# A change to a kernel

A Trainium2 kernel in raw Bass. Each change is traced through the code before it is run; then its result is given, and at the end why.

## The inputs

From the reference program:

~~~python
D_MODEL = 1024
BATCH = 1
SEQ = 512
DEPTH = 2
GRID_W = 64
CTX_LEN = 256
EPS = 1e-6
LN_EPS = 64e-5
MIX_W = D_MODEL
CHUNK = 128
A_GROUPS = 4
A_WIDTH = MIX_W // 2
A_GDIM = A_WIDTH // A_GROUPS
B_HEAD = 64
B_WIDTH = MIX_W // 2
B_HEADS = B_WIDTH // B_HEAD
DECAY_LORA = 64
AAA_LORA = 64
GATE_LORA = 128
C_WIDTH = MIX_W
C_HEADS = 4
C_HEAD = C_WIDTH // C_HEADS
QKV_BLOCK = 4
C_CHUNK = 128
D_FF = 2816
N_EVEN = (DEPTH + 1) // 2
N_ODD = DEPTH // 2
AB_IN = 2 * A_WIDTH + 3 * B_WIDTH + 2 * DECAY_LORA + 2 * AAA_LORA + GATE_LORA
C_IN = 2 * C_WIDTH + 4 * C_HEADS
_first_inputs = first_inputs
_narrow_inputs = first_inputs
DN_HEADS = 4
DN_DK = 128
DN_DV = 128
DN_QK = DN_HEADS * DN_DK
DN_V = DN_HEADS * DN_DV
DN_CONV = 5
CHUNK_2 = 64
N_DIR = 2
CF_WIDTH = 512
CF_CONV = 31
N_BRANCH = 2
D_IN = sum(SIZES)
_drawn_inputs = setup_inputs
def setup_inputs(seed=0):
    out = dict(first_inputs(seed))
    for name, value in second_inputs(seed + 1).items():
        if name != "x":
            out[name + "_2"] = value
    return out
def setup_inputs(seed=0):
    import zlib
    import numpy as np
    out = dict(_drawn_inputs(seed))
    spreads = {}
    factors = {'dn_norm_w_2': 3.445,
     'cf_conv_b_2': 8.0,
     'cf_ln_w_2': 5.789,
     'cf_ln_b_2': 8.0,
     'gate_b_2': 8.0}
    for name, (base, spread) in spreads.items():
        noise = np.random.default_rng([zlib.crc32(name.encode()), seed]).standard_normal(out[name].shape)
        drawn = base * np.exp(spread * noise) if base else spread * noise
        out[name] = __import__('jax').numpy.asarray(drawn.astype(out[name].dtype))
    for name, factor in factors.items():
        out[name] = (out[name] * factor).astype(out[name].dtype)
    return out
~~~

## The kernel

This version passes the check below. Parts that the changes do not touch are left out, as marked.

~~~python
from contextlib import ExitStack, contextmanager
import math
import concourse.bass as bass
from concourse import mybir
F32 = mybir.dt.float32
ALU = mybir.AluOpType
ACT = mybir.ActivationFunctionType
AX = mybir.AxisListType.X
P = 128
D = 1024
KD = D // P
CTX, LAT = 256, 512
T = CTX + LAT
# ... lines 14 to 17 left out
RC = 64
# ... lines 19 to 21 left out
SLOTS = 4
ROWS, COLS = 8, 64
VECTORS = [("c", 16), ("ada_b", 96), ("mix_pre", 16), ("mix_post", 16), ("ffn_pre", 16), ("ffn_post", 16),
# ... lines 25 to 44 left out
        for lv in range(6):
# ... lines 46 to 49 left out
    return np.concatenate([np.asarray(x, np.float32) for x in parts], 1)
# ... lines 51 to 63 left out
        for lv in range(7):
# ... lines 65 to 67 left out
    return np.concatenate([np.asarray(x, np.float32) for x in parts], 1)
# ... lines 69 to 76 left out
class Signal:
    def __init__(self, sem):
        self.sem = sem
# ... lines 80 to 82 left out
        if who.turn is None or self not in who.per:
            return k
        return who.turn * who.per[self] + k
    def skip(self, who, n):
        self.seen[who.name] = self.seen.get(who.name, 0) + n
class Engine:
    def __init__(self, name, e):
        self.name, self.e, self.turn, self.per = name, e, None, {}
        self.items = 0
        self.also = {}
        self.tiles = 0
    def wait_ge(self, sig, n=1):
        self.e.wait_ge(sig.sem, sig.due(self, n))
    @contextmanager
    def repeat(self, n, per):
        if n == 1:
            yield 0
            return
        with self.e.Fori(0, n) as i:
            before = {s: s.seen.get(self.name, 0) for s in SIGNALS}
            self.turn, self.per = i, per
            yield i
            self.turn = None
        for s in SIGNALS:
            got = s.seen.get(self.name, 0) - before[s]
            assert got == per.get(s, 0), (self.name, s.label, got, per.get(s, 0))
            s.seen[self.name] = before[s] + got * n
# ... lines 110 to 113 left out
def build(nc, A, out, ctx):
    SIGNALS.clear()
    V, S, G, M = nc.vector, nc.scalar, nc.gpsimd, nc.tensor
# ... lines 117 to 125 left out
    ring = [sb(f"ring{i}", 8 * P) for i in range(SLOTS)]
    vec = sb("vec", NVEC)
    gen = sb("gen", NGC)
    mods = sb("mods", 2 * 96)
    modv = sb("modv", 6 * KD * 2)
    small = sb("small", 256)
    xT = x_all[:, :].rearrange("p (k t) -> p k t", k=KD)
    hT = h_all[:, :].rearrange("p (k t) -> p k t", k=KD)
    ones, ident, halves, ident64 = gen[:, 0:P], gen[:, P:2 * P], gen[:, 2 * P:3 * P], gen[:, 3 * P:3 * P + 64]
    ARENA = (nc.sbuf_bytes_remaining - 512) // 4
    arena = sb("arena", ARENA)
    psum = [ctx.enter_context(nc.psum_tensor(f"bank{i}", [P, 512], F32)) for i in range(8)]
    class Room:
        def __init__(self, at=0, end=ARENA, where=arena):
# ... lines 140 to 144 left out
    def cols(name, at=0, n=1):
        return vec[:, COL[name] + at:COL[name] + at + n]
# ... lines 147 to 150 left out
    landed = [signal(f"block_landed{i}") for i in range(SLOTS)]
    item_done = signal("block_used")
# ... lines 153 to 162 left out
    dve_step = signal("dve_step")
# ... lines 164 to 166 left out
    made_act = signal("act_made")
    prod = signal("product_ready")
    prod_act = signal("product_ready_act")
    to_act = signal("dve_to_act")
# ... lines 171 to 176 left out
    def link(e, step, ins):
        ins.then_inc(step.sem, 1)
        e.wait_ge(step)
    def loaded(e, n):
        e.e.wait_ge(extra_in.sem, 16 * n)
    def phase(e):
        if e.name != "sp":
            e.e.drain().then_inc(phase_done.sem, 1)
        e.wait_ge(phase_done, 4)
    def weights_sp(sp, w, n, width):
        def one(src, slot):
            sp.wait_ge(item_done)
            sp.e.dma_start(ring[slot][:, 0:width], src).then_inc(landed[slot].sem, 16)
        turns = n // SLOTS if n >= 2 * SLOTS else 0
        if turns:
            with sp.repeat(turns, {item_done: SLOTS}) as i:
                for j in range(SLOTS):
                    one(w[bass.ds(i * SLOTS + j, 1)].rearrange("a p n -> (a p) n"), (sp.items + j) % SLOTS)
        for j in range(turns * SLOTS, n):
            one(w[j], (sp.items + j) % SLOTS)
        sp.items += n
    def product_pe(pe, n, rhs, segs, parts=(8,), loop=True):
        def one(tile, item):
            pe.wait_ge(tile_read)
            done = 0
            for b, nk in enumerate(parts):
                slot = (item + b) % SLOTS
                pe.wait_ge(landed[slot], 16)
# ... lines 205 to 209 left out
                ins.then_inc(item_done.sem, 1)
        per = len(parts)
        turns = n // 4 if loop and n >= 8 else 0
        if turns:
            counts = {landed[i]: 16 * per for i in range(SLOTS)}
# ... lines 215 to 220 left out
        pe.items += n * per
        pe.tiles += n
    def tiles_act(act, n, evict, per=1, loop=True):
        def one(i, j):
            act.wait_ge(item_done, per)
            evict(i, (act.tiles + j) % 2).then_inc(tile_read.sem, 1)
        turns = n // 4 if loop and n >= 8 else 0
        if turns:
            with act.repeat(turns, {item_done: 4 * per, **act.also}) as t:
# ... lines 230 to 234 left out
    rtN = arena[:, 0:T]
    def rms_act(act, src, scratch, n, segs, rt):
        lo, hi = segs[0][0], segs[-1][0] + segs[-1][1]
        for k in range(n):
            S.activation(scratch(k)[:, lo:hi], src(k)[:, lo:hi], ACT.Square).then_inc(sq_ready.sem, 1)
        act.wait_ge(ms_ready)
        S.activation(rt[:, lo:hi], rt[:, lo:hi], ACT.Sqrt).then_inc(root_ready.sem, 1)
# ... lines 242 to 248 left out
    def rms_dve(dve, segs, rt, scale, eps=EPS):
# ... lines 250 to 255 left out
        lo, hi = segs[0][0], segs[-1][0] + segs[-1][1]
        link(dve, dve_step, V.reciprocal(rt[:, lo:hi], rt[:, lo:hi]))
    def mod_col(i, k, seg):
        at = (i * KD + k) * 2 + (seg[0] == 0)
        return modv[:, at:at + 1]
    def prenorm_dve(dve, segs, rt, weight=None):
        rms_dve(dve, segs, rt, 1.0 / D)
        lo, hi = segs[0][0], segs[-1][0] + segs[-1][1]
        for k in range(KD):
            if weight is None:
                V.tensor_tensor(hT[:, k, lo:hi], xT[:, k, lo:hi], rt[:, lo:hi], ALU.mult).then_inc(scaled.sem, 1)
            else:
                V.scalar_tensor_tensor(hT[:, k, lo:hi], xT[:, k, lo:hi], weight[:, k:k + 1], rt[:, lo:hi],
                                       ALU.mult, ALU.mult)
    def prenorm_act(act, segs, which):
        for k in range(KD):
            act.wait_ge(scaled)
            for seg in segs:
                t = hT[:, k, seg[0]:seg[0] + seg[1]]
                S.activation(t, t, ACT.Identity, bias=mod_col(which + 1, k, seg), scale=mod_col(which, k, seg))
    def residual_dve(dve, segs, y, rt, which):
        rms_dve(dve, segs, rt, 1.0 / D)
        for k in range(KD):
            for seg in segs:
                a, b = seg[0], seg[0] + seg[1]
                ins = V.scalar_tensor_tensor(y(k)[:, a:b], y(k)[:, a:b], mod_col(which, k, seg), rt[:, a:b],
                                             ALU.mult, ALU.mult)
        link(dve, dve_step, ins)
# ... lines 284 to 317 stand in the diff
    kd0T = take4(room)
    kdT = [kd0T, kT]
    GT = [take4(room), take4(room)]
    bT = [take4(room), take4(room)]
    rest_at = room.at
    gT = h_all[:, 0:4 * T].rearrange("p (j t) -> p j t", j=4)
    yacc = h_all[:, 4 * T:8 * T].rearrange("p (n j v) -> p n j v", n=T // RC, v=RC)
# ... lines 325 to 336 left out
    level_mask = [[rcons[:, RC * (4 + 6 * d + lv):RC * (5 + 6 * d + lv)] for lv in range(6)] for d in range(2)]
    resets = tail.take(T)
    loraw = tail.take(1536)
    def raw_seg(p, seg, tap):
        at = (0 if seg[0] == 0 else CTX + 1) + tap
        return raw[p][:, at:at + seg[1]]
    def mixer_ab_in_pe(pe):
        for j in range(4):
            pe.wait_ge(landed[(pe.items + j) % SLOTS], 16)
        for t in range(6):
            if t >= 2:
                pe.wait_ge(room_pe)
            for k in range(KD):
                slot = (pe.items + k // 2) % SLOTS
                ins = M.matmul(psum[4 + t % 2][:, :], hT[:, k, t * P:(t + 1) * P],
                               ring[slot][:, (k % 2) * 512:(k % 2) * 512 + 512], start=(k == 0), stop=(k == KD - 1))
                if t == 5 and k % 2:
                    ins.then_inc(item_done.sem, 1)
            if t < 5:
                ins.then_inc(prod_act.sem, 1)
        pe.items += 4
        product_pe(pe, 19, lambda k, seg: hT[:, k, seg[0]:seg[0] + seg[1]], BOTH)
    def mixer_ab_in_act(act):
        for t in range(6):
            if t < 5:
                act.wait_ge(prod_act)
            else:
                act.wait_ge(item_done, 4)
# ... lines 365 to 375 left out
        tiles_act(act, 1, plain(lambda i: lora[:, 1, :], ACT.Identity))
        tiles_act(act, 1, plain(lambda i: lora[:, 2, :], ACT.Sigmoid))
        for i in range(12):
            act.wait_ge(item_done)
# ... lines 380 to 404 left out
    def mixer_ab_load_sp(sp):
        sp.e.dma_start(rcons, A["rwkv_masks"][:, 0:16 * RC]).then_inc(extra_in.sem, 16)
        sp.e.dma_start(resets, A["rwkv_masks"][:, 16 * RC:16 * RC + T]).then_inc(extra_in.sem, 16)
        sp.e.dma_start(loraw, A["lora_w"]).then_inc(extra_in.sem, 16)
        sp.e.dma_start(wsT, A["a_wsT"]).then_inc(extra_in.sem, 16)
        sp.e.dma_start(bs_rep, A["a_bs"].partition_broadcast(P)).then_inc(extra_in.sem, 16)
# ... lines 411 to 477 left out
    def lora_act(act):
        for kind, d, j in LORA:
            act.wait_ge(prod_act)
            for seg in BOTH:
                src, a, b = bank_of(act.tiles % 2, seg), seg[0], seg[0] + seg[1]
                if kind == 2:
                    ins = S.activation(gT[:, j, a:b], src, ACT.Identity)
                elif kind == 0:
                    ins = S.activation(GT[d][:, j, a:b], src, ACT.Sigmoid, bias=cols("b_w0", 4 * d + j))
                else:
                    ins = S.activation(bT[d][:, j, a:b], src, ACT.Sigmoid, bias=cols("b_a0", 4 * d + j))
            ins.then_inc(tile_read.sem, 1)
            act.tiles += 1
    def lora_dve(dve):
        link(dve, dve_step, V.tensor_scalar(small[:, 48:52], cols("b_ka", 0, 4), -1.0, 1.0, ALU.mult, ALU.add))
# ... lines 493 to 499 left out
        for kind, d, j in LORA[8:16]:
            dve.wait_ge(tile_read)
            a, k = bT[d][:, j, :], kT[:, j, :]
            link(dve, dve_step, V.tensor_scalar(raw[d][:, 0:T], a, cols("b_ka", j), small[:, 48 + j:49 + j],
# ... lines 504 to 506 left out
        tile_read.skip(dve, 4)
    NCH = T // RC
    scan_a, scan_b = Room(0, KD * T, x_all), Room(rest_at + 16 * RC)
    def scan_take(n):
        return (scan_a if scan_a.at + n <= scan_a.end else scan_b).take(n)
# ... lines 512 to 524 left out
    def four(bank, at=0):
        return bank[:, at:at + 256].rearrange("p (j t) -> p j t", j=4)
# ... lines 527 to 531 left out
    def rwkv_pe(pe):
        B = [[psum[4 * d + i] for i in range(4)] for d in range(2)]
        for i in range(NCH):
            for d in range(2):
                n = chunk_of(d, i)
                pe.wait_ge(made)
                for a, src in enumerate((lambda j: vT[:, j, n * RC:(n + 1) * RC], lambda j: XX[d][:, 1, j, :],
                                         lambda j: XX[d][:, 0, j, :])):
                    dst = four(B[d][2 + a // 2], 256 * (a % 2))
                    ins = each_head(lambda j: dst[:, j, :], src, lambda j: ident64)
                ins.then_inc(prod_act.sem, 1)
                for a in range(2):
                    dst = B[d][a][:, :].rearrange("p (j a t) -> p j a t", j=4, a=2)
                    ins = each_head(lambda j: dst[:, j], lambda j: XX[d][:, a, j, :], lambda j: KR[d][:, j])
                ins.then_inc(prod.sem, 1)
            for d in range(2):
                pe.wait_ge(made)
# ... lines 549 to 555 stand in the diff
                    each_head(lambda j: p[:, j, :], lambda j: LM[d][lv % 2][:, j, :],
                              lambda j: XX[d][:, 0, j, :]).then_inc(prod_act.sem, 1)
                for d in range(2):
                    pe.wait_ge(made_act)
                    dx, dt = four(B[d][1]), four(B[d][1], 256)
                    if lv < 5:
# ... lines 562 to 571 left out
            for d in range(2):
                pe.wait_ge(made)
                pe.wait_ge(made_act)
# ... lines 575 to 577 left out
            for d in range(2):
                pe.wait_ge(made_act)
# ... lines 580 to 588 left out
    def rwkv_act(act):
        B = [[psum[4 * d + i] for i in range(4)] for d in range(2)]
        for i in range(NCH):
# ... lines 592 to 598 left out
            for d in range(2):
                act.wait_ge(prod_act)
                S.activation(TOK[d][:, 0:2], B[d][2][:, :].rearrange("p (a j t) -> p a j t", a=2, j=4), ACT.Identity)
                S.activation(TOK[d][:, 2], four(B[d][3]), ACT.Identity).then_inc(made_act.sem, 1)
            for lv in range(1, 6):
                for d in range(2):
                    act.wait_ge(prod_act)
                    S.activation(PM[d][:, :, :], four(B[d][0]), ACT.Identity).then_inc(made_act.sem, 1)
            for d in range(2):
                act.wait_ge(prod_act)
                S.activation(RH[d][:, :, :], four(B[d][2]), ACT.Identity).then_inc(made_act.sem, 1)
            for d in range(2):
                act.wait_ge(prod_act)
                S.activation(NSA[d][:, :, :], four(B[d][2], 256), ACT.Identity, scale=-1.0).then_inc(made_act.sem, 1)
    def rwkv_dve(dve):
        B = [[psum[4 * d + i] for i in range(4)] for d in range(2)]
        eye = ident64.unsqueeze(1).to_broadcast([P, 4, RC])
# ... lines 616 to 618 left out
        for i in range(NCH):
            for d in range(2):
                n = chunk_of(d, i)
                at = slice(n * RC, (n + 1) * RC)
                dve.wait_ge(to_dve)
                V.tensor_tensor(KR[d][:, :, 1, :], rT[:, :, at], EM[d][:, :, 1 - d:65 - d], ALU.mult)
                V.tensor_tensor(KR[d][:, :, 0, :], kkT[:, :, at], EM[d][:, :, d:64 + d], ALU.mult)
                V.tensor_tensor(XX[d][:, 0], bT[d][:, :, at], PM[d][:, :, :], ALU.mult)
                V.tensor_copy(PCOL[d], EM[d][:, :, 64 - 64 * d])
                V.tensor_tensor(XX[d][:, 1], kdT[d][:, :, at], PM[d][:, :, :], ALU.mult).then_inc(made.sem, 1)
            for d in range(2):
                dve.wait_ge(prod)
                level = lambda lv: level_mask[d][lv].unsqueeze(1).to_broadcast([P, 4, RC])
                mask = order_mask[d].unsqueeze(1).to_broadcast([P, 4, 2, RC])
# ... lines 633 to 637 left out
            for d in range(2):
                level = lambda lv: level_mask[d][lv].unsqueeze(1).to_broadcast([P, 4, RC])
# ... lines 640 to 642 left out
            for lv in range(1, 6):
                for d in range(2):
                    level = lambda lv: level_mask[d][lv].unsqueeze(1).to_broadcast([P, 4, RC])
                    if lv < 5:
                        V.tensor_tensor(LM[d][(lv + 1) % 2], SC[d][0][:, :, 0, :], level(lv + 1), ALU.mult)
                    dve.wait_ge(prod)
                    p = B[d][1][:, :].rearrange("p (a j t) -> p a j t", a=2, j=4)
                    if lv < 5:
# ... lines 651 to 653 left out
            for d in range(2):
                n = chunk_of(d, i)
                dve.wait_ge(prod)
                link(dve, dve_step, V.tensor_tensor(ST[d], ST[d], four(B[d][3]), ALU.add))
                V.tensor_tensor(ST[d], ST[d], PCOL[d].unsqueeze(2).to_broadcast([P, 4, RC]), ALU.mult)
                y = four(B[d][3], 256)
                if n not in visited:
                    visited.add(n)
                    ins = V.tensor_copy(yacc[:, n], y)
# ... lines 663 to 668 stand in the diff
        for j in range(4):
            pe.wait_ge(tile_read)
            for n in range(NCH):
                bank, at = (psum[2 * (j % 2) + 1], n * RC) if n < 4 else (psum[2 * (j % 2)], (n - 4) * RC)
                for h in HALF:
                    ins = M.matmul(bank[h, at:at + RC], yacc[h, n, j, :], ident64[h], start=True, stop=True)
# ... lines 675 to 681 left out
        bonus_read.skip(pe, 1)
    def rwkv_out_act(act):
        act.wait_ge(ms_ready)
        S.activation(ystat[:, 48:96], ystat[:, 48:96], ACT.Sqrt).then_inc(root_ready.sem, 1)
        for j in range(4):
            act.wait_ge(prod_act)
            for seg in BOTH:
                ins = S.activation(GT[1][:, j, seg[0]:seg[0] + seg[1]], bank_of(j % 2, seg), ACT.Identity,
                                   bias=cols("b_ln_b", j), scale=cols("b_ln_g", j))
            ins.then_inc(tile_read.sem, 1)
    def rwkv_out_dve(dve):
# ... lines 693 to 697 left out
        for j in range(4):
            V.scalar_tensor_tensor(bT[0][:, j, :], bT[0][:, j, :], cols("b_rk", j), rT[:, j, :], ALU.mult, ALU.mult)
        link(dve, dve_step, V.tensor_reduce(ystat[:, 0:48], y, AX, ALU.add))
        link(dve, dve_step, V.tensor_scalar(ystat[:, 0:48], ystat[:, 0:48], 1.0 / RC, None, ALU.mult))
        spread = lambda a: ystat[:, a:a + 48].unsqueeze(2).to_broadcast([P, 48, RC])
# ... lines 703 to 725 left out
    def keep(dst, segs, func=ACT.Identity):
# ... lines 727 to 746 left out
    def ffn_act(act, layer, segs):
        lo, hi = segs[0][0], segs[-1][0] + segs[-1][1]
        with act.repeat(KF // 2, {item_done: 4, conv_ready: 2, pair_free: 2}) as t:
            for q in range(2):
                act.wait_ge(item_done)
# ... lines 752 to 760 left out
                act.wait_ge(item_done)
# ... lines 762 to 770 left out
    def ffn_dve(dve, layer, segs):
# ... lines 772 to 775 left out
        lo, hi = segs[0][0], segs[-1][0] + segs[-1][1]
# ... lines 777 to 825 left out
    RA, RB, RX, RW, RK = (rows.take(T) for _ in range(5))
# ... lines 827 to 832 left out
    def mlstm_load_sp(sp):
        for dst, src in ((mmask[:, 0:4 * P], A["delta_masks"][:, 0:4 * P]), (diag4, A["delta_masks"][:, 18 * P:19 * P]),
                         (gcols, A["gate_cols"]), (bdw.rearrange("p a n o -> p (a n o)"), A["qkv_blocks"])):
            sp.e.dma_start(dst, src).then_inc(extra_in.sem, 16)
# ... lines 837 to 841 left out
    def mlstm_in_act(act):
# ... lines 843 to 847 left out
        for k in range(KD):
            act.wait_ge(to_act)
# ... lines 850 to 872 left out
    def mlstm_in_dve(dve):
        for k in range(KD):
            dve.wait_ge(tile_read)
            shift3_dve(dve, xmT[:, k, :], xcT[:, k, :], lambda tap: cols("c_conv", 8 * tap + k), BOTH, dve_step)\
                .then_inc(to_act.sem, 1)
        tile_read.skip(dve, 9)
    def mlstm_mid_pe(pe):
# ... lines 880 to 897 left out
        pe.wait_ge(made_act)
# ... lines 899 to 908 left out
    def mlstm_mid_act(act):
        r = slice(0, 64)
        act.wait_ge(to_act)
        link(act, act_step, S.activation(RW[r, :], RX[r, :], ACT.Abs))
        S.activation(RW[r, :], RW[r, :], ACT.Exp, scale=-1.0).then_inc(to_dve.sem, 1)
        act.wait_ge(to_act)
        S.activation(RW[r, :], RW[r, :], ACT.Ln).then_inc(to_dve.sem, 1)
        for n in range(KD):
            for what, scale in (("v", 1.0), ("k", C_SCALE)):
# ... lines 918 to 921 left out
                S.activation(dst[:, 2:6, P * n:P * n + P], psum[2 * p][:, :].rearrange("p (c f) -> p c f", c=4),
                             ACT.Identity, scale=scale).then_inc(tile_read.sem, 1)
# ... lines 924 to 927 left out
            S.activation(kqT[:, n, :], psum[2 * p + 1][:, :], ACT.Identity, scale=C_SCALE).then_inc(tile_read.sem, 1)
            act.tiles += 1
        act.wait_ge(to_act)
# ... lines 931 to 933 left out
        S.activation(RK[r, :], RK[r, :], ACT.Exp).then_inc(made_act.sem, 1)
# ... lines 935 to 937 left out
    def mlstm_mid_dve(dve):
        r = slice(0, 64)
        loaded(dve, 9)
        V.tensor_copy(RX[r, :], RX[64:128, :]).then_inc(to_act.sem, 1)
# ... lines 942 to 955 left out
        V.tensor_scalar(RW[r, :], RW[r, :], 1.0, None, ALU.add).then_inc(to_act.sem, 1)
# ... lines 957 to 967 left out
        for i in range(NC6):
            for d, q in enumerate((slice(0, 32), slice(32, 64))):
                c = mchunk(d, i)
                src, dst = RA[q, P * c:P * c + P], RK[q, P * c:P * c + P]
                if d:
                    src, dst = src[:, ::-1], dst[:, ::-1]
# ... lines 974 to 992 left out
        V.tensor_tensor(chunks(RK), chunks(RA), per(6), ALU.subtract).then_inc(to_act.sem, 1)
        V.engine_nop().then_inc(made.sem, 1)
# ... lines 995 to 1000 left out
    def mlstm_scan_pe(pe):
# ... lines 1002 to 1013 left out
        def second(u):
            i, d, h = UNITS[u]
            c, b = mchunk(d, i), psum[4 * (u % 2):4 * (u % 2) + 4]
            pe.wait_ge(made_act)
# ... lines 1018 to 1041 left out
    def mlstm_scan_act(act):
        def first(u):
# ... lines 1044 to 1047 left out
            S.activation(kwb[u % 2], ktk[:, c, 256 * h:256 * h + 256], ACT.Identity, scale=ctk[:, c, 3, d, h:h + 1])\
                .then_inc(made_act.sem, 1)
            if c >= 2:
                act.wait_ge(to_act)
# ... lines 1052 to 1066 left out
    def mlstm_scan_dve(dve):
        seen = set()
        def first(u):
# ... lines 1070 to 1074 left out
            V.tensor_tensor(tb[u % 2], b[:, P:2 * P], neg128[d], ALU.subtract).then_inc(to_act.sem, 1)
# ... lines 1076 to 1125 left out
    def mlstm_out_dve(dve):
# ... lines 1127 to 1133 left out
        V.tensor_tensor(h4, h4, mstat.unsqueeze(2).to_broadcast([P, 16, 256]), ALU.mult).then_inc(made.sem, 1)
# ... lines 1135 to 1175 left out
    def delta_load_sp(sp, l):
        if l == 0:
            sp.e.dma_start(dmask, A["delta_masks"][:, 0:18 * P]).then_inc(extra_in.sem, 16)
        for dst, src in ((wab, A[f"ab_cols{l}"]), (alog, A[f"decay_rows{l}"].partition_broadcast(P))):
            sp.e.dma_start(dst, src).then_inc(extra_in.sem, 16)
# ... lines 1181 to 1189 left out
    def delta_in_act(act, l):
        act.wait_ge(to_act)
        link(act, act_step, S.activation(gl, gx, ACT.Abs))
        link(act, act_step, S.activation(gl, gl, ACT.Exp, scale=-1.0))
        S.activation(gl, gl, ACT.Ln, bias=ones[:, 0:1]).then_inc(to_dve.sem, 1)
# ... lines 1195 to 1197 left out
        for i in range(13):
            if i < 12:
                act.wait_ge(item_done)
# ... lines 1201 to 1203 left out
            if i:
                act.wait_ge(to_act)
                S.activation(qkvT[:, i - 1, :], qkvT[:, i - 1, :], ACT.Silu)
        tiles_act(act, 4, lambda i, p: S.activation(zaT[:, i, :], bank_of(p, LATENT[0]), ACT.Silu), loop=False)
    def delta_in_dve(dve, l):
# ... lines 1209 to 1213 left out
        V.tensor_tensor(gx, psum[6][:, 0:64].rearrange("p (c a m) -> p c a m", c=NL, a=2)[:, :, 0, :],
                        alog[:, 8:16].unsqueeze(1).to_broadcast([P, NL, 8]), ALU.add).then_inc(to_act.sem, 1)
# ... lines 1216 to 1219 left out
        for i in range(12):
# ... lines 1221 to 1224 left out
            for tap in range(1, 5):
# ... lines 1226 to 1228 left out
                else:
                    ins.then_inc(to_act.sem, 1)
# ... lines 1231 to 1237 left out
    def delta_norm_act(act):
        for r in range(2):
            if r:
                act.wait_ge(to_act)
# ... lines 1242 to 1244 left out
    def delta_norm_dve(dve):
        for r in range(2):
            dve.wait_ge(sum_ready)
            if r == 0:
                V.engine_nop().then_inc(to_act.sem, 1)
# ... lines 1250 to 1258 left out
    def delta_turn_pe(pe):
# ... lines 1260 to 1265 left out
        pe.wait_ge(made_act)
        for c in range(NL):
            for d in range(2):
                at = 8 * c + 4 * d
# ... lines 1270 to 1272 left out
    def delta_turn_act(act):
        for c in range(NL):
# ... lines 1275 to 1277 left out
            if c == 0:
                ins.then_inc(made_act.sem, 1)
            S.activation(vtok2[:, c], psum[b + 1][:, :].rearrange("p (h v) -> p h v", h=4), ACT.Identity)
        act.wait_ge(to_act)
# ... lines 1282 to 1284 left out
    def delta_turn_dve(dve):
# ... lines 1286 to 1288 left out
        V.tensor_tensor(kdc, Gt, Gc, ALU.subtract).then_inc(to_act.sem, 1)
# ... lines 1290 to 1296 left out
    def delta_scan_pe(pe):
        B = [[psum[4 * d + i] for i in range(4)] for d in range(2)]
        for i in range(NL):
            for d in range(2):
                c = i if d == 0 else NL - 1 - i
                at = slice(P * c, P * c + P)
# ... lines 1303 to 1310 left out
            for lv in range(7):
                for d in range(2):
# ... lines 1313 to 1315 left out
                    ins.then_inc((prod if lv == 0 else prod_act).sem, 1)
                if lv == 0:
                    continue
                for d in range(2):
                    pe.wait_ge(made_act)
# ... lines 1321 to 1334 left out
    def delta_scan_act(act):
        B = [[psum[4 * d + i] for i in range(4)] for d in range(2)]
        for i in range(NL):
            for d in range(2):
# ... lines 1339 to 1343 left out
                act.wait_ge(to_act)
# ... lines 1345 to 1347 left out
            for lv in range(1, 7):
                for d in range(2):
                    act.wait_ge(prod_act)
                    S.activation(PMd[d], B[d][0][:, :].rearrange("p (h t) -> p h t", h=4), ACT.Identity)\
                        .then_inc(made_act.sem, 1)
    def delta_scan_dve(dve):
        B = [[psum[4 * d + i][:, :].rearrange("p (h t) -> p h t", h=4) for i in range(4)] for d in range(2)]
# ... lines 1355 to 1357 left out
        for i in range(NL):
            for d in range(2):
                c = i if d == 0 else NL - 1 - i
                at = slice(P * c, P * c + P)
                level = lambda lv: lev_d[d][lv].unsqueeze(1).to_broadcast([P, 4, P])
                dve.wait_ge(to_dve)
                V.tensor_tensor(DM[d], DM[d], neg_d[d].unsqueeze(1).to_broadcast([P, 4, P]), ALU.add)\
                    .then_inc(to_act.sem, 1)
# ... lines 1366 to 1405 left out
    def branch_act(act, l):
        for i in range(4):
            act.wait_ge(item_done)
# ... lines 1409 to 1411 left out
            act.wait_ge(item_done)
            S.activation(vbb[i % 2], bank_of((act.tiles + 1) % 2, LATENT[0]), ACT.Identity).then_inc(tile_read.sem, 1)
# ... lines 1414 to 1438 left out
    def join_pe(pe):
# ... lines 1440 to 1453 left out
        for n in range(KD):
            slot = pe.items % SLOTS
            if n >= 2:
                pe.wait_ge(joined)
            pe.wait_ge(landed[slot], 16)
# ... lines 1459 to 1462 left out
            ins.then_inc(item_done.sem, 1)
# ... lines 1464 to 1466 left out
        for n in range(KD):
            slot = pe.items % SLOTS
            if n >= 2:
                pe.wait_ge(joined)
            pe.wait_ge(landed[slot], 16)
# ... lines 1472 to 1474 left out
            ins.then_inc(item_done.sem, 1)
            pe.items += 1
        joined.skip(pe, 2)
    def join_act(act, l):
        act.wait_ge(to_act)
# ... lines 1480 to 1484 left out
        act.wait_ge(to_act)
        for j in range(4):
            S.activation(ccT[:, j, :], ccT[:, j, :], ACT.Silu, bias=cols("cf_ln_b", 4 * l + j),
                         scale=cols("cf_ln_w", 4 * l + j)).then_inc(to_dve.sem, 1)
        item_done.skip(act, 16)
    def join_dve(dve, l):
        item_done.seen[dve.name] = SLOTS + blocks_before[l]
# ... lines 1492 to 1494 left out
        spread = mean.unsqueeze(1).to_broadcast([P, 4, LAT])
        ins = V.tensor_tensor(ccT, ccT, spread, ALU.subtract)
        link(dve, dve_step, ins)
        V.engine_nop().then_inc(to_act.sem, 1)
# ... lines 1499 to 1505 left out
        V.tensor_tensor(o, o, dstat.unsqueeze(2).to_broadcast([P, 16, P]), ALU.mult).then_inc(made.sem, 1)
# ... lines 1507 to 1510 left out
        V.tensor_tensor(ccT, ccT, spread, ALU.mult).then_inc(to_act.sem, 1)
        for h in range(4):
            dve.wait_ge(prod)
            V.scalar_tensor_tensor(zaT[:, h, :], psum[h][:, :], cols("dn_norm", l), zaT[:, h, :], ALU.mult, ALU.mult)
# ... lines 1515 to 1527 left out
    def tile_ready(dve):
        dve.wait_ge(item_done)
    def final_dve(dve):
        rms_dve(dve, LATENT, drt, 1.0 / D)
        for k in range(KD):
            V.scalar_tensor_tensor(hT[:, k, CTX:T], xT[:, k, CTX:T], cols("final_w", k), drt[:, CTX:T],
                                   ALU.mult, ALU.mult)
    block = ctx.enter_context(nc.Block())
    @block.sync
    def _(e):
        sp = Engine("sp", e)
# ... lines 1539 to 1549 stand in the diff
        weights_sp(sp, A["ab_out"], 8, 8 * P)
        weights_sp(sp, A["ffn_up0"], 2 * KF, 8 * P)
        weights_sp(sp, A["ffn_down0"], 24, 8 * P)
        phase(sp)
        phase(sp)
        phase(sp)
        mlstm_load_sp(sp)
        weights_sp(sp, A["c_in"], 17, 8 * P)
        weights_sp(sp, A["c_out"], 8, 8 * P)
        weights_sp(sp, A["ffn_up1"], 2 * KF, 8 * P)
        weights_sp(sp, A["ffn_down1"], 24, 8 * P)
        for _ in range(8):
            phase(sp)
        for l in range(2):
            delta_load_sp(sp, l)
            weights_sp(sp, A[f"d_in{l}"], 16, 8 * P)
            weights_sp(sp, A[f"d_branch{l}"], 28, 8 * P)
            weights_sp(sp, A[f"d_join{l}"], 8, 8 * P)
            weights_sp(sp, A[f"d_out{l}"], 8, 8 * P)
            for _ in range(7):
                phase(sp)
        phase(sp)
        e.dma_start(out, hT[:, :, CTX:T]).then_inc(stored.sem, 16)
        sp.wait_ge(stored, 16)
    @block.tensor
    def _(e):
        pe = Engine("pe", e)
# ... lines 1577 to 1585 stand in the diff
        spatial_pe(pe)
        phase(pe)
        lora_pe(pe)
        phase(pe)
        rwkv_pe(pe)
        phase(pe)
# ... lines 1592 to 1638 left out
        rms_pe(pe, lambda k: hT[:, k, :], KD, LATENT)
        phase(pe)
    @block.scalar
    def _(e):
        act = Engine("act", e)
        e.sem_inc(tile_read.sem, 2)
# ... lines 1645 to 1652 stand in the diff
        phase(act)
        spatial_act(act)
        phase(act)
# ... lines 1656 to 1661 stand in the diff
        tiles_act(act, 8, keep(yT_l0, BOTH), loop=False)
        act.e.drain()
        rms_act(act, yT_l0, sq_l0, KD, BOTH, rtB)
        phase(act)
        rms_act(act, lambda k: xT[:, k, :], lambda k: hT[:, k, :], KD, BOTH, frt)
        prenorm_act(act, BOTH, 3)
# ... lines 1668 to 1670 left out
        act.e.drain()
# ... lines 1672 to 1685 left out
        act.e.drain()
# ... lines 1687 to 1693 left out
        act.e.drain()
# ... lines 1695 to 1709 left out
            join_act(act, l)
            phase(act)
        rms_act(act, lambda k: xT[:, k, :], lambda k: hT[:, k, :], KD, LATENT, drt)
        phase(act)
    @block.vector
    def _(e):
# ... lines 1716 to 1726 stand in the diff
        spatial_dve(dve)
        phase(dve)
        lora_dve(dve)
        phase(dve)
        rwkv_dve(dve)
        phase(dve)
# ... lines 1733 to 1738 stand in the diff
        prenorm_dve(dve, BOTH, frt)
        phase(dve)
        ffn_dve(dve, 0, BOTH)
        V.drain().then_inc(made.sem, 1)
        tile_read.skip(dve, 8)
        residual_dve(dve, BOTH, lambda k: hT[:, k, :], frt, 5)
        phase(dve)
        modv_dve(dve, 1)
# ... lines 1747 to 1756 left out
        tile_read.skip(dve, 8)
# ... lines 1758 to 1762 left out
        V.drain().then_inc(made.sem, 1)
        tile_read.skip(dve, 8)
        residual_dve(dve, LATENT, lambda k: hT[:, k, :], frt, 5)
        phase(dve)
        for l in range(2):
            prenorm_dve(dve, LATENT, drt, cols("norm_w", 8 * l, 8))
# ... lines 1769 to 1788 left out
def tiles_of(w, n=P):
    import numpy as np
    k, m = w.shape
    return np.ascontiguousarray(w.reshape(k // P, P, m // n, n).transpose(2, 1, 0, 3)).reshape(m // n, P, -1)
def lay_out(I):
    import numpy as np
    r = lambda a: np.asarray(a).reshape(-1, P)
    rows = {"c": np.concatenate([r(I["c"]), r(I["c_ctx"])]), "ada_b": r(I["ada_b"]), "mix_pre": r(I["norm_mix_pre"]),
            "mix_post": r(I["norm_mix_post"]), "ffn_pre": r(I["norm_ffn_pre"]), "ffn_post": r(I["norm_ffn_post"]),
            "ffn_conv": r(I["ffn_conv"]), "ffn_conv_b": r(I["ffn_conv_b"]), "norm_w": r(I["norm_w_2"]),
            "qkv_conv": r(I["qkv_conv_w_2"]), "dn_norm": r(I["dn_norm_w_2"]), "cf_conv": r(I["cf_conv_w_2"]),
            "cf_conv_b": r(I["cf_conv_b_2"]), "cf_ln_w": r(I["cf_ln_w_2"]), "cf_ln_b": r(I["cf_ln_b_2"]),
            "gate_b": r(I["gate_b_2"]), "final_w": r(I["final_norm_w_2"])}
    for name, _ in VECTORS:
        if name not in rows:
            rows[name] = r(I[name])
    L = {"vectors": np.ascontiguousarray(np.concatenate([rows[n] for n, _ in VECTORS]).T),
         "gen_consts": general_constants(), "rwkv_masks": rwkv_constants(), "delta_masks": delta_constants()}
    x = np.concatenate([I["ctx"][0], I["x"][0]]).T
    L["x_in"] = np.ascontiguousarray(x.reshape(KD, P, T).transpose(1, 0, 2))
    w = I["ab_w_in"][0]
    aw = 512
    L["ab_v"] = np.ascontiguousarray(w[:, aw:2 * aw].reshape(4, 2, P, aw).transpose(0, 2, 1, 3)).reshape(4, P, 2 * aw)
    o = 2 * aw + 3 * 512
    L["ab_in"] = tiles_of(np.concatenate([w[:, 0:aw], w[:, o:o + 384], w[:, 2 * aw:o]], 1))
    lora = np.concatenate([I["b_w_up"][0].reshape(P, 512), I["b_a_up"][0].reshape(P, 512), I["b_g_up"][0]], 1)
    L["lora_w"] = np.ascontiguousarray(lora)
    L["a_wsT"] = np.ascontiguousarray(I["a_ws"][0].transpose(2, 0, 1)).reshape(P, 512)
    L["a_bs"] = I["a_bs"][0].reshape(512)
    L["ab_out"] = tiles_of(I["ab_w_out"][0])
    w = I["c_w_in"][0]
    gates = np.zeros((D, 4, 32), w.dtype)
    gates[:, :, 0:4] = w[:, 2 * D:].reshape(D, 4, 4)
    L["c_in"] = tiles_of(np.concatenate([w[:, :2 * D], gates.reshape(D, P)], 1))
    gc = np.zeros((4, 32), w.dtype)
    gc[0:2, 0:4], gc[2:4, 0:4] = I["c_bi"][0], I["c_bf"][0]
    L["gate_cols"] = gc.reshape(P, 1)
    L["c_out"] = tiles_of(I["c_w_out"][0])
    q = np.stack([I["c_wq"][0], I["c_wk"][0], I["c_wv"][0]]).reshape(3, KD, P, 4)
    L["qkv_blocks"] = np.ascontiguousarray(q.transpose(2, 0, 1, 3)).reshape(P, 96)
    for l in range(2):
        w = I["w_in_2"][l]
        L[f"d_in{l}"] = tiles_of(w[:, 0:2048])
        L[f"ab_cols{l}"] = np.ascontiguousarray(w[:, 2048:2064].reshape(KD, P, 16).transpose(1, 0, 2))
        L[f"decay_rows{l}"] = np.concatenate([I["a_log_2"][l].reshape(8), I["dt_bias_2"][l].reshape(8)])
        val, glu, rest = w[:, 2064:2576].reshape(D, 4, P), w[:, 2576:3088].reshape(D, 4, P), w[:, 3088:]
        L[f"d_branch{l}"] = tiles_of(np.concatenate([np.stack([glu, val], 2).reshape(D, 1024), rest], 1))
        both = np.concatenate([I["w_dn_out_2"][l], I["w_cf_out_2"][l]])
        L[f"d_join{l}"] = tiles_of(both)
        L[f"d_out{l}"] = tiles_of(I["w_out_2"][l])
    for l in range(2):
        L[f"ada_w{l}"] = tiles_of(I["ada_w"][l])
        up = I["ffn_up"][l].reshape(D, 2, KF, P).transpose(0, 2, 1, 3).reshape(D, 2 * DFF)
        L[f"ffn_up{l}"] = tiles_of(up)
        L[f"ffn_down{l}"] = down_blocks(I["ffn_down"][l])
    return L
def down_blocks(w):
    import numpy as np
    full = np.concatenate([w, np.zeros((2 * P, D), w.dtype)])
    t = tiles_of(full)
    return np.ascontiguousarray(t.reshape(KD, P, 3, 8 * P).transpose(0, 2, 1, 3)).reshape(24, P, 8 * P)
def kernel(**inputs):
# ... lines 1851 to 1854 left out
    arrays, A = {}, {}
    for name, a in lay_out({n: np.asarray(v) for n, v in inputs.items()}).items():
        a = np.ascontiguousarray(a)
        arrays[f"in_{name}_dram"] = a
        A[name] = nc.dram_tensor(f"in_{name}_dram", a.shape, mybir.dt.from_np(a.dtype), kind="ExternalInput").ap()
    out = nc.dram_tensor("out_0_dram", (P, KD, LAT), F32, kind="ExternalOutput").ap()
    program(nc, A, out)
    r = run_bass_kernel_spmd(nc, [arrays], core_ids=[0])
    got = r.results[0]["out_0_dram"]
    return np.ascontiguousarray(got.transpose(1, 0, 2).reshape(D, LAT).T).reshape(1, LAT, D)
~~~

## The check

Each version is built for the chip and then run in the instruction-level simulator with its race detector on. The run must end, and the outputs must be finite and agree with the reference within bounds. A version can fail by a data race, a semaphore race, a deadlock, NaN or inf, wrong values, a read of memory that it has not written, or a refusal by the build. The simulator fills memory that was never written with NaN and refuses most reads of bytes that still belong to an earlier tile. The race detector takes semaphore waits and drains, with what follows from them, as order. Queue order serves between TensorE's matmuls and transposes, except in the row-tile case below; on another engine it does not order a compute instruction's write after an earlier compute instruction's read, whatever the distance. It also counts as data races, when nothing orders them, two engines on one PSUM bank and 32-partition quadrant, reads included; two matmuls from different row tiles of one tiling mode into one bank and quadrant; and two Pool instructions in which different Q7 cores both read or both write the same 16 partitions, the cores being counted from each operand's start partition. A wait on an engine's compute instruction covers its earlier compute instructions. Most reads of SBUF or PSUM bytes last written under another tensor's name are refused, padding included.

## Change 1, to the kernel above

~~~diff
--- before.py
+++ after.py
@@ -284,34 +284,38 @@
         lo, hi = segs[0][0], segs[-1][0] + segs[-1][1]
         for k in range(KD):
             V.tensor_tensor(xT[:, k, lo:hi], xT[:, k, lo:hi], y(k)[:, lo:hi], ALU.add)
-    def ada_pe(pe, layer):
-        bank = psum[7 - layer]
-        counts = {landed[i]: 16 for i in range(SLOTS)}
-        cs = small[:, 0:16].rearrange("p (s k) -> p k s", s=2)
-        with pe.repeat(12, counts) as i:
-            for j in range(4):
-                slot = (pe.items + j) % SLOTS
-                pe.wait_ge(landed[slot], 16)
-                for k in range(KD):
-                    ins = M.matmul(bank[:, bass.ds(i * 8 + 2 * j, 2)], ring[slot][:, k * P:(k + 1) * P], cs[:, k, :],
-                                   start=(k == 0), stop=(k == KD - 1))
-                ins.then_inc(item_done.sem, 1)
-        pe.items += 48
-        M.drain().then_inc(prod.sem, 1)
-    def ada_dve(dve, layer):
-        dve.wait_ge(prod)
-        mod = mods[:, 96 * layer:96 * layer + 96].rearrange("p (n s) -> p n s", s=2)
-        V.tensor_tensor(mod, psum[7 - layer][:, 0:96].rearrange("p (n s) -> p n s", s=2),
-                        cols("ada_b", 48 * layer, 48).unsqueeze(2).to_broadcast([P, 48, 2]), ALU.add)
-    def modv_dve(dve, layer):
+    ADA_FIRST = 16
+    cs = small[:, 0:16].rearrange("p (s k) -> p k s", s=2)
+    ada_b = cols("ada_b", 0, 96).unsqueeze(2)
+    mod_tiles = mods[:, :].rearrange("p (n s) -> p n s", s=2)
+    def ada_pe(pe, out2):
+        slot = pe.items % SLOTS
+        pe.wait_ge(landed[slot], 16)
+        for k in range(KD):
+            ins = M.matmul(out2, ring[slot][:, k * P:(k + 1) * P], cs[:, k, :], start=(k == 0), stop=(k == KD - 1))
+        ins.then_inc(item_done.sem, 1)
+        pe.items += 1
+    def ada_dve(src, lo, hi):
+        return V.tensor_tensor(mod_tiles[:, lo:hi], src.rearrange("p (n s) -> p n s", s=2),
+                               ada_b[:, lo:hi].to_broadcast([P, hi - lo, 2]), ALU.add)
+    def ada_share(i):
+        rest = 96 - ADA_FIRST
+        return ADA_FIRST + rest * i // NCH, ADA_FIRST + rest * (i + 1) // NCH
+    def modv_pre_dve(layer, a, pre):
         mod = mods[:, 96 * layer:96 * layer + 96].rearrange("p (i k s) -> p i k s", i=6, s=2)
         mv = modv[:, :].rearrange("p (i k s) -> p i k s", i=6, s=2)
+        wpre = cols(pre, 8 * layer, 8).unsqueeze(2).to_broadcast([P, 8, 2])
+        V.scalar_tensor_tensor(mv[:, a], mod[:, a + 1], 1.0, wpre, ALU.add, ALU.mult)
+        return V.tensor_copy(mv[:, a + 1], mod[:, a])
+    def modv_post_dve(layer, a, post):
+        mod = mods[:, 96 * layer:96 * layer + 96].rearrange("p (i k s) -> p i k s", i=6, s=2)
+        mv = modv[:, :].rearrange("p (i k s) -> p i k s", i=6, s=2)
+        wpost = cols(post, 8 * layer, 8).unsqueeze(2).to_broadcast([P, 8, 2])
+        V.tensor_tensor(mv[:, a + 2], mod[:, a + 2], wpost, ALU.mult)
+    def modv_dve(dve, layer):
         for a, pre, post in ((0, "mix_pre", "mix_post"), (3, "ffn_pre", "ffn_post")):
-            wpre = cols(pre, 8 * layer, 8).unsqueeze(2).to_broadcast([P, 8, 2])
-            wpost = cols(post, 8 * layer, 8).unsqueeze(2).to_broadcast([P, 8, 2])
-            V.scalar_tensor_tensor(mv[:, a], mod[:, a + 1], 1.0, wpre, ALU.add, ALU.mult)
-            V.tensor_copy(mv[:, a + 1], mod[:, a])
-            V.tensor_tensor(mv[:, a + 2], mod[:, a + 2], wpost, ALU.mult)
+            modv_pre_dve(layer, a, pre)
+            modv_post_dve(layer, a, post)
     room = Room()
     take4 = lambda r: r.take(4 * T).rearrange("p (j t) -> p j t", j=4)
     uT, rT, vT, kkT, kT = (take4(room) for _ in range(5))
@@ -549,7 +553,11 @@
                 pe.wait_ge(made_act)
                 p = four(B[d][0])
                 each_head(lambda j: p[:, j, :], lambda j: LM[d][0][:, j, :], lambda j: ident64).then_inc(prod.sem, 1)
+            ada_lo, ada_hi = ada_share(i)
             for lv in range(1, 6):
+                for n in range(ada_lo + lv - 1, ada_hi, 5):
+                    at = 256 + 2 * (n - ada_lo)
+                    ada_pe(pe, B[0][0][:, at:at + 2])
                 for d in range(2):
                     pe.wait_ge(made)
                     p = four(B[d][0])
@@ -663,6 +671,8 @@
                 else:
                     ins = V.tensor_tensor(yacc[:, n], yacc[:, n], y, ALU.add)
                 link(dve, step_through, ins)
+            lo, hi = ada_share(i)
+            ada_dve(B[0][0][:, 256:256 + 2 * (hi - lo)], lo, hi)
     visited = set()
     def rwkv_out_pe(pe):
         pe.wait_ge(made)
@@ -1539,11 +1549,12 @@
         e.dma_start(vec[:, :], A["vectors"]).then_inc(inputs_in.sem, 16)
         e.dma_start(gen[:, :], A["gen_consts"]).then_inc(inputs_in.sem, 16)
         e.dma_start(xT, A["x_in"]).then_inc(inputs_in.sem, 16)
-        weights_sp(sp, A["ada_w0"], 48, 8 * P)
-        weights_sp(sp, A["ada_w1"], 48, 8 * P)
+        weights_sp(sp, A["ada_w0"][0:ADA_FIRST], ADA_FIRST, 8 * P)
         mixer_ab_load_sp(sp)
         weights_sp(sp, A["ab_v"], 4, 8 * P)
         weights_sp(sp, A["ab_in"], 19, 8 * P)
+        weights_sp(sp, A["ada_w0"][ADA_FIRST:48], 48 - ADA_FIRST, 8 * P)
+        weights_sp(sp, A["ada_w1"], 48, 8 * P)
         for _ in range(3 + 3):
             phase(sp)
         e.dma_start(xT, A["x_in"]).then_inc(moved.sem, 16)
@@ -1577,9 +1588,10 @@
         e.sem_inc(item_done.sem, SLOTS)
         pe.wait_ge(inputs_in, 48)
         pe.wait_ge(made_act)
-        ada_pe(pe, 0)
-        ada_pe(pe, 1)
         rms_pe(pe, lambda k: hT[:, k, :], KD, BOTH)
+        for n in range(ADA_FIRST):
+            ada_pe(pe, psum[7][:, 2 * n:2 * n + 2])
+        M.drain().then_inc(prod.sem, 1)
         phase(pe)
         mixer_ab_in_pe(pe)
         phase(pe)
@@ -1645,8 +1657,9 @@
         item_done.skip(act, SLOTS)
         act.wait_ge(inputs_in, 48)
         S.activation(small[:, 0:16], cols("c", 0, 16), ACT.Silu).then_inc(made_act.sem, 1)
-        item_done.skip(act, 96)
+        item_done.skip(act, ADA_FIRST)
         rms_act(act, lambda k: xT[:, k, :], lambda k: hT[:, k, :], KD, BOTH, rtN)
+        act.wait_ge(to_act)
         prenorm_act(act, BOTH, 0)
         phase(act)
         mixer_ab_in_act(act)
@@ -1656,6 +1669,7 @@
         lora_act(act)
         phase(act)
         rwkv_act(act)
+        item_done.skip(act, 96 - ADA_FIRST)
         phase(act)
         rwkv_out_act(act)
         phase(act)
@@ -1716,11 +1730,10 @@
         dve = Engine("dve", e)
         tile_read.skip(dve, 2)
         dve.wait_ge(inputs_in, 48)
-        ada_dve(dve, 0)
-        ada_dve(dve, 1)
-        link(dve, dve_step, V.memset(small[:, 41:42], 0.0))
-        modv_dve(dve, 0)
         prenorm_dve(dve, BOTH, rtN)
+        dve.wait_ge(prod)
+        link(dve, dve_step, ada_dve(psum[7][:, 0:2 * ADA_FIRST], 0, ADA_FIRST))
+        modv_pre_dve(0, 0, "mix_pre").then_inc(to_act.sem, 1)
         phase(dve)
         mixer_ab_in_dve(dve)
         phase(dve)
@@ -1733,6 +1746,9 @@
         rwkv_out_dve(dve)
         phase(dve)
         tile_read.skip(dve, 8)
+        modv_dve(dve, 0)
+        V.engine_nop().then_inc(dve_step.sem, 1)
+        dve.wait_ge(dve_step)
         dve.wait_ge(moved, 16)
         residual_dve(dve, BOTH, yT_l0, rtB, 2)
         phase(dve)
~~~

### Trace

1. Hunks in order.
   - Helpers: `ada_pe` becomes one tile per call, `ada_dve` takes a range, and `ada_share` and a split modv appear (`small`, `ring`, `mods`, `modv`).
   - `rwkv_pe`: `ada_pe` calls inside `for lv in range(1, 6)`, output in `B[0][0]` = psum[0], columns 256 and up.
   - `rwkv_dve`: `ada_dve` at the end of each chunk reads psum[0].
   - SP: 16 tiles of `ada_w0` first, the other 32 plus 48 after `ab_in`.
   - PE start: rms first, then 16 tiles into psum[7], one `prod`.
   - ACT: `item_done.skip` split into 16 and 80, one new wait on `to_act`.
   - DVE start: prenorm, wait `prod`, ada, modv pre; the memset of `small[:, 41:42]` goes.
   - DVE after `rwkv_out`: full `modv_dve(dve, 0)` with an `engine_nop` link.

2. Startup counts. `prod` had two drains and two DVE waits; it now has one of each. `to_act` gains one increment, on the copy in `modv_pre_dve`, and one ACT wait before `prenorm_act`. That copy is the second modv instruction, and a wait on an engine's compute instruction covers its earlier compute instructions, so the scale columns are written too. `link(... ada_dve(...))` orders `mods` before modv reads it. The mix_pre part needs `mod[:, 0]` and `mod[:, 1]`, tiles 0..15, and ADA_FIRST is 16. These agree.

3. Does psum[7] meet the rms banks? The old code had DVE reading psum[7] and psum[6] while `rms_pe` could run after the PE drain, with no wait on DVE between. Those reads would conflict if rms used either bank. The new matmuls are read only after `M.drain().then_inc(prod.sem, 1)`. `phase` precedes the mixer. No startup conflict is visible. `rms_pe` itself is left out.

4. Removed memset of column 41. No printed line reads that column; an unseen one cannot be judged. The step on `dve_step` that went with it is replaced by the link on `ada_dve`.

5. Ring order at the SP. Items are 16, then 4, then 19, so 39 are issued before the late tiles. The slot is `(sp.items + j) % SLOTS`, thus tile 16 lands in slot 39 % 4 = 3. PE reaches `rwkv_pe` with items = 16 + 4 + 19 = 39, slot 3. This matches. The SP blocks inside `weights_sp` until `rwkv_pe` consumes, and then runs its phases late. In `phase`, `if e.name != "sp"` keeps the SP from incrementing, so no other engine waits for it. There is no cycle. 80 tiles are loaded and `ada_share` hands out 80 over NCH = 12.
   The ACT skip of 96 becomes 16 + 80, and the 80 come after `rwkv_act`, before the next item user. That sum closes.

6. Tile order inside a share, chunk i = 0: `ada_share(0)` = (16, 22). lv = 1 gives n in range(16, 22, 5) = 16, 21. lv = 2 gives 17, lv = 3 gives 18, lv = 4 gives 19, lv = 5 gives 20. The ring holds tiles 16, 17, 18, 19, 20, 21 in that order, because SP walks `w` upward and `lay_out` still uses `tiles_of(I["ada_w"][l])`. The second call (n = 21) takes the item of tile 17 and writes it at column 256 + 2*5 = 266. The third (n = 17) takes tile 18. Hence tiles 17..21 of `mods` are permuted.
   Middle chunk i = 6: (56, 62), the same pattern. Last, i = 11: lo = 16 + 880//12 = 89, hi = 96, seven tiles, visited 89, 94, 90, 95, 91, 92, 93 against ring order 89..95. The values are finite and wrong on every schedule, but are seen only when outputs are compared, or later in the data flow.

7. Bank order in `rwkv_pe`, iteration 0. PE issues the LM products: `each_head(lambda j: p[:, j, :], lambda j: LM[d][0]..., ident64).then_inc(prod.sem, 1)` with p = `four(B[d][0])`, so for d = 0 this is psum[0], columns 0..255, all partitions. Then lv = 1 starts, and its first PE work is now `ada_pe(pe, B[0][0][:, 256:258])` for n = 16, then 266:268 for n = 21. The only wait ahead of these is `pe.wait_ge(landed[slot], 16)`, a DMA wait. The `pe.wait_ge(made)` of lv = 1 comes after.

8. Does another engine touch psum[0] in that window? The LM products increment `prod`, and in `rwkv_dve` and elsewhere `prod` is the DVE's signal, while ACT's is `prod_act`. The DVE block that follows the SC stage is `for d in range(2): level = ...` with lines 640 to 642 left out. It is the one that answers these two `prod` increments, and the product in `four(B[d][0])` is read by nobody in the printed `rwkv_act` before lv = 1, whose first read of that bank follows a new product. The next old write to psum[0] stood behind `pe.wait_ge(made)`, which is exactly the DVE's release. So the DVE reads psum[0] after `prod`, and the added matmuls write psum[0] with no wait on that read.

9. Do the different columns save it? The ada columns start at 256 and the DVE reads 0..255. The Trainium skill's PSUM page makes the hazard bank × 32-partition quadrant, whatever the address. The check counts it as a data race as well. `landed` depends on `item_done` increments by PE, which say nothing of the DVE's progress.

10. Later levels. At lv = 2 the earlier ACT copy of psum[0] signalled `made_act`, and PE waited for both d in lv = 1 before reaching the lv = 2 ada call. Ordered. The same holds for lv = 3 to 5.
   The DVE `ada_dve` at chunk end follows the last `prod` waits, whose matmuls follow the ada ones. The next chunk's write of psum[0] waits `made`, raised by DVE instructions later than `ada_dve`. Ordered.

11. Accumulate bits: each ada group runs start to stop without interleaving, and bit clears leave data, so columns 256 and up survive PE writes at 0..255.

12. The late `modv_dve(dve, 0)` comes phases after the last `ada_dve`, and its `engine_nop` with a `dve_step` wait covers the writes before `residual_dve` reads them. Rewriting modv parts 0 and 1 follows the ACT prenorm reads by several phases.

13. Weighing. Two faults stand: the permuted tiles (certain, visible in values at the end) and the unordered psum[0] access at lv = 1 in the first chunk, which the race detector should report while running. The latter rests on the DVE reader in lines 640 to 642, inferred from the `prod`/`made` pairing. The forecast is a data race first, with wrong values behind it.

Verdict before the run: it fails with a data race (chance of passing: 2 in 100).

### Result

The version failed with a data race.

~~~text
PsumBankConflict: PSUM bank conflict (core 0): PE WRITE(bank0) and the earlier DVE READ(bank0) both use PSUM bank 0, partitions 0-31, and nothing orders them: the earlier instruction is DVE instruction #190 and engine PE is only synchronized with DVE instructions through #188.
Prior Instruction I-15154 : DVE TensorScalarPtr wait:S[product_ready]>=8 out=[dt.float32@x_all_set+3072:[[6144, 128], [1, 256]]] in=[dt.float32@bank0_set:[[512, 128], [1, 256]], -1, dt.float32@gen_set+384:[[448, 128], [0, 4], [1, 64]]] op0=AluOpType.mult reverse0=False op1=AluOpType.add reverse1=False apply_transpose=False is_tensor_scalar_addr=False is_scalar_tensor_tensor=True is_tensor_tensor_scan=False negate_second_output=False  update:S[dve_made]++1
Current Instruction I-1603 :  PE Matmult wait:S[block_landed3]>=160 out=[dt.float32@bank0_set+256:[[512, 128], [1, 2]]] in=[dt.float32@small_set:[[256, 128], [8, 2]], dt.float32@ring3_set:[[1024, 128], [1, 128]]] start_tensor_calc=True stop_tensor_calc=False tile_size=(128, 128) tile_position=(0, 0) 
~~~

## Trying a fix

Steps 7 to 9 found this: the matmul into `bank0_set+256` waits only on `block_landed3`, while DVE #190 reads bank0 and PE is synchronized through #188. The repair needs the `d = 0` `made` wait first. Step 6's permuted tiles need consecutive ranges.

~~~diff
--- before.py
+++ after.py
@@ -556,9 +556,10 @@
             ada_lo, ada_hi = ada_share(i)
             for lv in range(1, 6):
-                for n in range(ada_lo + lv - 1, ada_hi, 5):
-                    at = 256 + 2 * (n - ada_lo)
-                    ada_pe(pe, B[0][0][:, at:at + 2])
+                share = ada_hi - ada_lo
                 for d in range(2):
                     pe.wait_ge(made)
+                    if d == 0:
+                        for tile in range(share * (lv - 1) // 5, share * lv // 5):
+                            ada_pe(pe, B[0][0][:, 256 + 2 * tile:258 + 2 * tile])
                     p = four(B[d][0])
                     each_head(lambda j: p[:, j, :], lambda j: LM[d][lv % 2][:, j, :],
~~~

The `made` wait that already guards the next product in psum[0] now guards the added matmuls; later levels also stand behind the previous `made_act`. The ranges cover each share once and in ring order, so all counts stay. The risk lies in left-out lines: another user of psum[0] columns 256 and up before `ada_dve`, or of `small` columns 0 to 15. Neither seems likely, so a pass is expected. Chance of passing: 85 in 100.

The patched version passed the check.

The run confirms that the `made` wait and the consecutive ranges together pass; neither was run alone, and the patched version was not run on a chip. It cures the race: the added matmuls now follow the DVE's release of bank 0. It gives up their overlap with the wait for `d = 0`, also at `lv` 2 to 5, where step 10 had found order enough. The remarks on other users of psum[0] and `small` were guesses at left-out lines.

## Why change 1 failed

The rule is the check's: two engines on one PSUM bank and 32-partition quadrant need an order, reads included, whatever the columns. Before the change, `pe.wait_ge(made)` stood ahead of the next write to that bank.

The second fault has its own rule: a ring is consumed in the order in which it was filled, so the output column of each `ada_pe` call must follow that order.

A chip could be harmed as well. The Trainium skill's PSUM page says that a TensorE write overlapping a VectorE read in one bank and quadrant raises `PSUM_COLLISION`, and that the read can return wrong data.

The trace in hindsight. The forecast of a data race was right. Steps 7 to 9 decided it. Step 8 inferred the reader from the `prod`/`made` pairing, because its lines are left out; the message confirms it, with `product_ready` waited for and `dve_made` raised.

Step 6's arithmetic holds: the shares are (16, 22), (56, 62) and (89, 96), and the last was visited in the order 89, 94, 90, 95, 91, 92, 93. Its effect was never run by itself, since the race came first and the patched version mends both.

Step 3 left `rms_pe` open, and step 4 an unseen reader of column 41. The patched version keeps both parts of the change and passes, so neither fails this check.

To carry over. When matmuls are slotted into an existing PE sequence on spare columns of a used PSUM bank, check that they are ordered after the other engines' earlier accesses to the same bank and 32-partition quadrant, since separate columns give no protection. Also compare their visiting order with the order in which the ring is filled.
